# A change to a kernel

A Trainium2 kernel in raw Bass. Each change is traced through the code before it is run; then its result is given, and at the end why.

## The inputs

From the reference program:

~~~python
D_MODEL = 1024
BATCH = 1
SEQ = 512
DEPTH = 1
HEAD_DIM = 64
RWKV_WIDTH = D_MODEL // 2
RWKV_HEADS = RWKV_WIDTH // HEAD_DIM
DECAY_LORA = 64
ICLR_LORA = 64
RWKV_GN_EPS = 64e-5
NSA_WIDTH = D_MODEL // 4
NSA_HEADS = NSA_WIDTH // HEAD_DIM
N_BRANCH = 3
CMP_BLOCK = 32
CMP_STRIDE = 16
SEL_BLOCK = 64
SEL_TOPK = 16
WINDOW = 512
MEM_LEN = 256
MEM_WIDTH = D_MODEL // 4
MEM_HEADS = 4
MEM_HEAD_DIM = MEM_WIDTH // MEM_HEADS
MIX_WIDTH = RWKV_WIDTH + NSA_WIDTH + MEM_WIDTH
ROPE_THETA = 500000.0
ROPE_DIM = HEAD_DIM // 4
Q_BLOCK = 128
NORM_EPS = 1e-6
NEG_INF = -1e30
FORCE_SCORE = 1e4
RWKV_SIZES = (RWKV_WIDTH, RWKV_WIDTH, RWKV_WIDTH, RWKV_WIDTH, DECAY_LORA, ICLR_LORA)
NSA_SIZES = (NSA_WIDTH, NSA_WIDTH, NSA_HEADS * N_BRANCH) + (HEAD_DIM,) * 6
MEM_SIZES = (MEM_WIDTH, MEM_WIDTH)
RWKV_COLS = sum(RWKV_SIZES)
NSA_COLS = sum(NSA_SIZES)
MEM_COLS = sum(MEM_SIZES)
IN_COLS = RWKV_COLS + NSA_COLS + MEM_COLS
DEPTH_2 = 2
CHUNK = 64
QBLOCK = 128
EPS = 1e-6
SB_DH = 64
def setup_inputs(seed=0):
    out = dict(first_inputs(seed))
    for name, value in second_inputs(seed + 1).items():
        if name != "x":
            out[name + "_2"] = value
    return out
def setup_inputs(seed=0):
    import zlib
    import numpy as np
    out = dict(_drawn_inputs(seed))
    spreads = {}
    factors = {'rwkv_w_up': 8.0,
     'rwkv_k_k': 3.803,
     'rwkv_ln_w': 3.191,
     'rwkv_ln_b': 6.769,
     'nsa_gate_b': 4.463,
     'nsa_out_g': 2.962,
     'mem_out_g': 2.835,
     'ev_norm_2': 3.02,
     'diff_lq1_2': 8.0,
     'diff_subln_2': 5.265,
     'mla_g_cq_2': 8.0,
     'mla_g_ckv_2': 8.0,
     'od_norm_2': 6.231,
     'xa_norm_2': 8.0,
     'xa_mem_norm_2': 8.0,
     'final_norm_2': 2.845}
    for name, (base, spread) in spreads.items():
        noise = np.random.default_rng([zlib.crc32(name.encode()), seed]).standard_normal(out[name].shape)
        drawn = base * np.exp(spread * noise) if base else spread * noise
        out[name] = jnp.asarray(drawn.astype(out[name].dtype))
    for name, factor in factors.items():
        out[name] = (out[name] * factor).astype(out[name].dtype)
    return out
~~~

## The kernel

This version passes the check below. Parts that the changes do not touch are left out, as marked.

~~~python
from contextlib import ExitStack
from itertools import zip_longest
import concourse.bass as bass
from concourse import mybir
F32 = mybir.dt.float32
F32R = mybir.dt.float32r
ALU = mybir.AluOpType
ACT = mybir.ActivationFunctionType
AX = mybir.AxisListType.X
P = 128
T = 512
ND = 8
# ... lines 13 to 32 left out
class Counts:
# ... lines 34 to 44 left out
    def tell(self, eng, *key, frees=None):
        self.n[eng] += 1
        self.at[eng, key] = self.n[eng]
        if frees is not None:
            self.release[frees] = (eng, key)
        return self.sems[eng], 1
    def also(self, eng, *key):
        self.at[eng, key] = self.n[eng]
    def done(self, eng, *key):
        return self.sems[eng], 0 if self.counting else self.at[eng, key]
# ... lines 55 to 63 left out
    def take(self, *key, bank=None):
        if bank is None:
            bank = self.which[self.turn % len(self.which)]
            self.turn += 1
        self.prev[key], self.holder[bank], self.where[key] = self.holder.get(bank), key, bank
        return self.banks[bank]
    def clear(self, *key):
        prev = self.prev[key]
        if prev is None or self.counting:
            return self.sems["pe"], 0
        return self.done(self.release[prev][0], *self.release[prev][1])
    def bank(self, *key):
        return self.banks[self.where[key]]
    def unit(self, name, u):
# ... lines 78 to 89 left out
    def take(self, *args, **kwargs):
        return self
class Memory:
    pass
def weave(*lanes):
    lanes = list(lanes)
    while lanes:
        for lane in list(lanes):
            if next(lane, "end") == "end":
                lanes.remove(lane)
def chain(*streams):
    for s in streams:
        yield from s
# ... lines 103 to 108 left out
def tr(pe, M, out, in_):
    n = in_.shape[0]
    return pe.transpose(out, in_, M.C("ident")[0:n, 0:n])
def round_unit(K, M, a, u):
    a.wait_ge(*K.landed(f"raw{u % 4}", u // 4 + 1))
    if u >= 3:
        a.wait_ge(*K.done("pe", "unit", u - 3))
    a.activation(M.wr[u % 3][:, 0:1024], M.raw[u % 4], ACT.Copy).then_inc(*K.tell("act", "hi", u))
# ... lines 117 to 125 left out
def weight_lo(K, M, v):
    u = K.next_unit("dve") + 2
    if u < len(K.units):
        rest_unit(K, M, v, u)
def dense(K, M, pe, key, name, unit, hi, lo, nk=8, m=(0, 128), n=T, wk=0, fresh=None, same=None, last=True, k0=0,
          inside=None, order=None, at=6):
    u = K.unit(name, unit) if same is None else same
    w = M.wr[u % 3]
    b = K.take(*key)
    out = b[0:m[1] - m[0], 0:n]
    pe.wait_ge(*K.clear(*key))
    pe.wait_ge(*K.done("dve", "lo", u))
    order = order or range(nk)
    for k in order:
        w_hi = w[:, (wk + k) * 128 + m[0]:(wk + k) * 128 + m[1]]
        w_lo = w[:, 1024 + (wk + k) * 128 + m[0]:1024 + (wk + k) * 128 + m[1]]
        if fresh is not None:
            pe.wait_ge(*K.done("dve", *fresh, "lo", k0 + k))
        if inside is not None and k == at:
            inside()
        mm(pe, out, w_hi, hi[k], k == order[0], False)
        mm(pe, out, w_hi, lo[k], False, False)
        done = mm(pe, out, w_lo, hi[k], False, k == order[-1])
    done.then_inc(*K.tell("pe", *key))
    if last:
        K.also("pe", "unit", u)
    return u
def split_hi(K, M, a, name, i, src, hi, gcol, width=T):
    a.activation(hi, src, ACT.Copy, scale=gcol).then_inc(*K.tell("act", *name, "hi", i))
# ... lines 155 to 158 left out
def square(K, a, name, i, src, acc, tmp, scale=1.0, adds="dve"):
# ... lines 160 to 162 left out
def add_square(K, v, name, i, acc, tmp, adds="dve"):
# ... lines 164 to 167 left out
def stats_tensor(K, M, pe, name, acc, n=T, last=7, ones="ones", adds="dve"):
    b = K.take(*name, "ss")
    pe.wait_ge(*K.clear(*name, "ss"))
    if last:
        pe.wait_ge(*K.done(adds, *name, "sum", last))
    else:
        pe.wait_ge(*K.done("act", *name, "sq", 0))
    mm(pe, b[:, 0:n], M.C(ones), acc, True, True).then_inc(*K.tell("pe", *name, "ss"))
# ... lines 176 to 178 left out
    K.table = "log"
# ... lines 180 to 184 left out
def stats_scalar(K, M, a, name, R, d, n=T):
# ... lines 186 to 188 left out
def tanh(K, a, out, in_, scale=1.0, bias=0.0):
    K.table = "exp"
    return a.activation(out, in_, ACT.Tanh, scale=scale, bias=bias)
def evac(K, M, v, key, dst, R, m=128, scale=None):
# ... lines 193 to 200 left out
def turn_tensor(K, M, pe, key, src, m=128):
# ... lines 202 to 205 left out
        done = tr(pe, M, b[:, j * m:j * m + m], src[0:m, j * 128:j * 128 + 128])
    done.then_inc(*K.tell("pe", *key, "t"))
def turn_scalar(K, a, key, dst, m=128):
    a.wait_ge(*K.done("pe", *key, "t"))
    a.activation(dst, K.bank(*key, "t")[:, 0:4 * m], ACT.Copy).then_inc(
        *K.tell("act", *key, "t", frees=(*key, "t")))
class Item:
    def __init__(self, i, nk, prods, outs, gate=None):
        self.i, self.nk, self.prods, self.outs, self.gate = i, nk, prods, outs, gate
class Heads:
    def __init__(self, key, items, scale, ready, values, pr, pt, st, mask=None, first=True):
        self.key, self.items, self.scale, self.ready, self.values = key, items, scale, ready, values
        self.pr, self.pt, self.st, self.mask, self.first = pr, pt, st, mask, first
        self.heads = range(len(items[0].prods))
    def place(self, tiles, n, hh):
        nk = self.items[n].nk
# ... lines 222 to 226 left out
def head_tensor(K, M, pe, h):
    end = len(h.items)
    for step in range(end + 2):
# ... lines 230 to 263 left out
        if 0 <= n < end:
            nk = h.items[n].nk
            pe.wait_ge(*K.done("dve", *h.key, "pr", n))
            for g, group in enumerate(h.banks(n)):
                b = K.take(*h.key, "t", n, g)
                pe.wait_ge(*K.clear(*h.key, "t", n, g))
                for z, hh in enumerate(group):
                    pr = h.place(h.pr, n, hh)
# ... lines 272 to 278 left out
def head_norms(K, v, h):
    w, end = len(h.heads), len(h.items)
    for step in range(end + 2):
        n = step - 1
        if 0 <= n < end:
            item, st = h.items[n], h.st[n % 2]
            v.wait_ge(*K.done("act", *h.key, "e", n, w - 1))
            v.reciprocal(st[:, 6:6 + w], st[:, 4:4 + w]).then_inc(*K.tell("dve", *h.key, "rec", n))
            if item.gate is not None:
                v.wait_ge(*K.own("dve"))
                v.tensor_tensor(st[:, 6:6 + w], st[:, 6:6 + w], item.gate, ALU.mult).then_inc(
                    *K.tell("dve", *h.key, "gate", n))
            v.wait_ge(*K.own("dve"))
            for hh in h.heads:
                pr = h.place(h.pr, n, hh)
                v.tensor_scalar(pr, pr, st[:, 6 + hh:7 + hh], None, ALU.mult).then_inc(
                    *K.tell("dve", *h.key, "pr", n))
        yield
def head_vector(K, M, v, h):
    end = len(h.items)
    for n in range(end + 2):
        if n < end:
            nk, st = h.items[n].nk, h.st[n % 2]
# ... lines 302 to 309 left out
def head_scalar(K, M, a, h):
    end = len(h.items)
    for step in range(end + 2):
        n = step
        if n < end:
            nk, st = h.items[n].nk, h.st[n % 2]
# ... lines 316 to 323 left out
        if 0 <= n < end:
            nk = h.items[n].nk
            if n >= 2:
                a.wait_ge(*K.done("pe", *h.key, "pv", n - 2))
            for g, group in enumerate(h.banks(n)):
                a.wait_ge(*K.done("pe", *h.key, "t", n, g))
                dst = h.pt[n % 2][0][:, 0:len(group) * nk] if len(group) > 1 else h.place(h.pt, n, group[0])
                a.activation(dst, K.bank(*h.key, "t", n, g)[:, 0:len(group) * nk], ACT.Copy).then_inc(
# ... lines 332 to 335 left out
    tanh(K, a, tmp, src, scale=0.5).then_inc(*K.tell("act", *key, "th"))
def silu_vector(K, v, key, src, tmp, dst=None):
# ... lines 338 to 341 left out
def block_norm_tensor(K, M, pe, key, sq):
# ... lines 343 to 345 left out
    mm(pe, b, M.C("blk"), sq, True, True).then_inc(*K.tell("pe", *key, "bn"))
# ... lines 347 to 358 left out
def memory_split_scalar(K, M, a, name, mem, gname, hi, acc, tmp, which=range(ND)):
# ... lines 360 to 362 left out
        square(K, a, name, i, mem[i], acc, tmp, adds="pool")
def memory_split_vector(K, M, v, name, mem, gname, hi, lo, which=range(ND)):
# ... lines 365 to 401 left out
def memory_scalar(K, M, a, name, n, vap, R):
    first = True
    for a0 in range(0, n, 2):
# ... lines 405 to 410 left out
        for u in (a0, a0 + 1):
# ... lines 412 to 415 left out
            a.activation(vap(0, u), b[:, 0:128], ACT.Copy).then_inc(*K.tell("act", *name, "vt0", u))
            a.activation(vap(1, u), b[:, 128:256], ACT.Copy).then_inc(
                *K.tell("act", *name, "vt", u, frees=(*name, "vt", u)))
N0, M0 = ("n", 0), ("m", 0)
def start_tensor(K, M, pe):
# ... lines 421 to 424 left out
    mm(pe, b[:, 0:2], M.C("ones")[0:64, :], M.ls[0:64, 0:2], True, True).then_inc(*K.tell("pe", "lam"))
# ... lines 426 to 507 left out
def masks_vector(K, M, v):
# ... lines 509 to 513 left out
    for q in range(2):
        v.tensor_copy(M.first.eye[half(q), :], M.C("ident")[half(q), half(q)]).then_inc(*K.tell("dve", "eye"))
# ... lines 516 to 535 left out
        done = mm(pe, K.bank(*k, "ti", h)[half(q), c * 64:c * 64 + 64], L.KR(c, 0)[half(h), half(q)],
                  L.a[half(h), at:at + 64], c == 0, True)
# ... lines 538 to 541 left out
        done = tr(pe, M, b[:, c * 128:c * 128 + 128], L.KR(c, 0))
# ... lines 543 to 587 left out
        done = mm(pe, K.bank(*k, "th", h)[half(h), at:at + 64], L.Xt[half(h), at:at + 64],
                  L.Z[half(h), q * 256 + c * 64:q * 256 + c * 64 + 64], c == 0 and q == 0, True)
# ... lines 590 to 604 left out
        done = tr(pe, M, b[:, c * 128:c * 128 + 128], L.TH[:, c * 128:c * 128 + 128])
# ... lines 606 to 670 left out
def inverse_scalar(K, M, a, k, L):
# ... lines 672 to 675 left out
    for l in range(1, 6):
        a.wait_ge(*K.done("pe", *k, "X", l))
        a.activation(L.Xt, K.bank(*k, "X", l), ACT.Copy).then_inc(*K.tell("act", *k, "X", l, frees=(*k, "X", l)))
# ... lines 679 to 686 left out
    for h in range(2):
        a.activation(L.TH[half(h), :], K.bank(*k, "th", h)[half(h), :], ACT.Copy).then_inc(
# ... lines 689 to 693 left out
    for q in range(2):
        a.activation(F4[half(q), :, half(q)], r3(K.bank(*k, "xd")[half(q), :], 8), ACT.Copy).then_inc(
# ... lines 696 to 698 left out
def columns_scalar(K, a, k, L, name):
    a.wait_ge(*K.done("pe", *k, name))
    for z in range(2):
        to = L.KB[z].rearrange("p (j w q) -> p j w q", j=4, w=2)[:, :, 0 if name == "kx" else 1, :]
        a.activation(to, r3(K.bank(*k, name)[:, z * 256:z * 256 + 256], 4), ACT.Copy).then_inc(
            *K.tell("act", *k, name, frees=(*k, name)))
def rwkv_tensor(K, M, pe, i, L):
# ... lines 706 to 718 left out
    pe.wait_ge(*K.clear(*k, "kn"))
    pe.wait_ge(*K.done("act", *k, "kk2"))
    mm(pe, b, M.C("blk"), L.tmp, True, True).then_inc(*K.tell("pe", *k, "kn"))
# ... lines 722 to 729 left out
    mm(pe, b, M.C("blk"), L.tmp, True, True).then_inc(*K.tell("pe", *k, "bon"))
# ... lines 731 to 793 left out
    mm(pe, b, M.C("blk"), L.tmp2, True, True).then_inc(*K.tell("pe", *k, "var"))
# ... lines 795 to 807 left out
        done = mm(pe, out, w[:, 1024 + at:1152 + at], M.hi[0][p], False, p == ND - 1)
# ... lines 809 to 812 left out
    M.begun[u] = n = K.unit("w_out", u)
# ... lines 814 to 826 left out
def out_scalar(K, M, a, places):
    a.wait_ge(*K.done("pe", "rw", 2, "y", 0 if places is HERE else 1))
    for p in places:
        a.wait_ge(*K.done("dve", "Y", 0, ORDER[p]))
        a.activation(M.hi[0][p], M.Y[ORDER[p]], ACT.Copy).then_inc(*K.tell("act", "y", 0, "hi", p))
# ... lines 832 to 843 left out
        done = mm(pe, b[half(h), 0:64], L.bt[:, at], L.B(c, h), False, not c)
# ... lines 845 to 862 left out
def rwkv_vector(K, M, v, i, L):
# ... lines 864 to 873 left out
    for name, x in (("w", L.sg), ("a", L.a)):
        v.wait_ge(*K.done("act", *k, name))
        v.tensor_scalar(x, x, 1.0, 0.5, ALU.add, ALU.mult).then_inc(*K.tell("dve", *k, "sg" + name))
        if name == "w":
            v.wait_ge(*K.own("dve"))
            for c in range(4):
                cs = slice(c * 128, c * 128 + 128)
                v.tensor_tensor_scan(L.S[:, cs], M.C("ones"), L.sg[:, cs], 0.0, ALU.mult, ALU.add).then_inc(
# ... lines 882 to 893 left out
    v.wait_ge(*K.done("pe", *k, "kn"))
    v.tensor_scalar(L.tmp, K.bank(*k, "kn"), 1e-24, 2.0 ** 30, ALU.max, ALU.mult).then_inc(
# ... lines 896 to 899 left out
    v.wait_ge(*K.done("act", *k, "kn"))
# ... lines 901 to 962 left out
def rwkv_scalar(K, M, a, i, L):
# ... lines 964 to 984 left out
    a.wait_ge(*K.done("dve", *k, "kn"))
    a.activation(L.tmp, L.tmp, ACT.Ln).then_inc(*K.tell("act", *k, "lnk"))
    a.wait_ge(*K.own("act"))
    a.activation(L.tmp, L.tmp, ACT.Exp, scale=-0.5).then_inc(*K.tell("act", *k, "kn"))
# ... lines 989 to 994 left out
    for name, dst, scale in (("vt", L.vt, 1.0), ("kt", L.kt, 1.0), ("bt", L.bt, -1.0)):
        a.wait_ge(*K.done("pe", *k, name))
        a.activation(dst, K.bank(*k, name), ACT.Copy, scale=scale).then_inc(*K.tell("act", *k, name, frees=(*k, name)))
# ... lines 998 to 1001 left out
    a.activation(L.AB[0], K.bank(*k, "ab", 0), ACT.Copy).then_inc(*K.tell("act", *k, "ab", 0, frees=(*k, "ab", 0)))
# ... lines 1003 to 1018 left out
def outputs_scalar(K, M, a, k, i, L, z):
# ... lines 1020 to 1022 left out
    a.activation(M.Y[i][:, to], b, ACT.Copy).then_inc(*K.tell("act", *k, "yc", z, frees=(*k, "y", z)))
# ... lines 1024 to 1036 left out
def rope_tensor(K, M, pe, key, rot, src, made):
# ... lines 1038 to 1040 left out
    mm(pe, b, M.C(rot), src, True, True).then_inc(*K.tell("pe", *key, "rot"))
def rope_vector(K, v, key, src, dst, cos, sin, tmp, made=None):
# ... lines 1043 to 1050 left out
    v.tensor_tensor(dst, dst, tmp, ALU.add).then_inc(*K.tell("dve", *key, "rope"))
# ... lines 1052 to 1100 left out
def nsa_vector(K, M, v):
# ... lines 1102 to 1167 left out
    v.tensor_copy(s.mask[:, 384:T], M.C("causal")).then_inc(*K.tell("dve", "mask"))
# ... lines 1169 to 1195 left out
        square(K, a, M0, i, g.mem[i], g.mem_acc, g.mem_tmp, adds="pool")
# ... lines 1197 to 1270 left out
def nsa_heads_scalar(K, M, a, z):
    s = M.nsa
    for hh in range(2):
        h = 2 * z + hh
        a.wait_ge(*K.done("pe", "cpt", h))
        a.activation(s.pt[1][hh][0:31, 0:T], K.bank("cpt", h)[0:31, :], ACT.Copy).then_inc(
# ... lines 1277 to 1324 left out
def mem_heads_scalar(K, M, a, z):
# ... lines 1326 to 1332 left out
    block_norm_square(K, a, ("memy", z), M.Y[6 + z], s.pr[1][0])
    yield
    block_norm_scalar(K, M, a, ("memy", z), s.pr[1][0])
# ... lines 1336 to 1340 left out
def first_layer(rwkv, nsa, heads, out, memory, mem, then=(), norms=()):
    weave(*norms, chain(rwkv(0), rwkv(1)),
          chain(both(chain(nsa(), heads(0), both(out(0), heads(1)), out(1)), chain(memory(), mem(0), mem(1))), then, both(rwkv(2), rwkv(3))))
def widen(K, *banks):
    K.ring(*banks)
    yield from ()
def split_scalar(K, M, a, name, layer, hi, which=range(ND)):
    for i in which:
        a.wait_ge(*K.done("dve", "Y", layer, i) if (layer, i) in M.by_dve else K.done("act", "Y", layer, i))
        a.activation(hi[i], M.Y[i], ACT.Copy).then_inc(*K.tell("act", *name, "hi", i))
def split_vector(K, M, v, name, hi, lo, which=range(ND)):
# ... lines 1352 to 1354 left out
FRONT, BACK = range(4), range(4, ND)
EVEN_BACK, ODD_BACK = (4, 6, 7, 5), (4, 5, 6, 7)
def half_tensor(K, M, pe, key, wname, u, half, hi, lo, unit, fresh=None, order=None):
    rows = (FRONT, BACK)[half]
    return dense(K, M, pe, (*key, half, u), wname, (u // 2 * 2, half), [hi[i] for i in rows], [lo[i] for i in rows],
                 nk=4, wk=u % 2 * 4, same=unit if u % 2 else None, last=u % 2 == 1, fresh=fresh, k0=rows[0],
                 order=order)
def front_tensor(K, M, pe, key, wname, name, hi, lo):
    yield
    unit = None
    for u in range(ND):
        unit = half_tensor(K, M, pe, key, wname, u, 0, hi, lo, unit, name if u == 0 else None)
        yield
def front_vector(K, M, v, key, name, hi, lo):
    split_vector(K, M, v, name, hi, lo, FRONT)
    yield
    for u in range(ND):
        if u % 2 == 0:
            weight_lo(K, M, v)
# ... lines 1374 to 1384 left out
def back_tensor(K, M, pe, key, wname, name, hi, lo, rows):
    unit, order = None, [i - BACK[0] for i in rows]
    for u in range(ND):
        unit = half_tensor(K, M, pe, key, wname, u, 1, hi, lo, unit, name if u == 0 else None, order)
# ... lines 1389 to 1397 left out
def residual_tensor(K, M, pe, key, wname, u0, hi, lo, fresh=None):
    for u in range(ND):
        dense(K, M, pe, (*key, u), wname, u0 + u, hi, lo, fresh=fresh if u == 0 else None)
def residual_vector(K, M, v, key, nxt=None):
    for u in range(ND):
        weight_lo(K, M, v)
# ... lines 1404 to 1408 left out
def back_vector(K, M, v, key, nxt):
    for u in range(ND + 1):
        if u % 2 == 0 and u < ND:
            weight_lo(K, M, v)
# ... lines 1413 to 1422 left out
def residual_scalar(K, M, a, key, nxt=None, each=1, adds="dve"):
# ... lines 1424 to 1434 left out
def between_vector(K, M, v):
    g = M.between
    for u in range(ND):
        if u:
            weight_lo(K, M, v)
# ... lines 1440 to 1472 left out
def project(K, M, v, key, dst, scale=None):
    weight_lo(K, M, v)
    if key == ("kr",):
        factors_vector(K, M, v)
    evac(K, M, v, key, dst, M.R, scale=scale)
def diff_tensor(K, M, pe, h, L):
    k, hi, lo = ("df", h), M.hi[1], M.lo[1]
    for n, u in (("q", h), ("k", 4 + h), ("v", 8 + h)):
        dense(K, M, pe, (*k, n), "ev_w_in", u, hi, lo)
# ... lines 1482 to 1485 left out
    for step in range(6):
        i = step
        if i < 4:
            nk = (i + 1) * 128
            for z in range(2):
# ... lines 1491 to 1495 left out
                mm(pe, b[:, 0:nk], L.q[zp, i * 128:i * 128 + 128], L.k[zp, 0:nk], True, True).then_inc(
# ... lines 1497 to 1508 left out
        if 0 <= i < 4:
            b = K.take(*k, "t", i)
            pe.wait_ge(*K.clear(*k, "t", i))
            pe.wait_ge(*K.done("dve", *k, "pr", i))
            for j in range(i + 1):
                done = tr(pe, M, b[:, j * 128:j * 128 + 128], L.pr[i % 2][:, j * 128:j * 128 + 128])
# ... lines 1515 to 1519 left out
    mm(pe, b, M.C("ones"), L.sq, True, True).then_inc(*K.tell("pe", *k, "ss"))
    yield
    yield
def diff_vector(K, M, v, h, L):
# ... lines 1524 to 1530 left out
    for step in range(6):
        i = step
        if i < 4:
            nk, st = (i + 1) * 128, L.st[i % 2]
            v.wait_ge(*K.done("pe", *k, "s", i, 1))
            for z in range(2):
                masked_max(K, v, K.bank(*k, "s", i, z)[:, 0:nk], M.even.dist(i), slope, st[:, 6 + z:7 + z], *k, "nmax", i)
# ... lines 1538 to 1546 left out
def diff_norms(K, M, v, h, L):
    k = ("df", h)
    yield from idle(3)
    for step in range(6):
        i = step - 1
        if 0 <= i < 4:
            nk, st, pr = (i + 1) * 128, L.st[i % 2], L.pr[i % 2]
            v.wait_ge(*K.done("act", *k, "e", i, 1))
            v.reciprocal(st[:, 4:6], st[:, 2:4]).then_inc(*K.tell("dve", *k, "rec", i))
            v.wait_ge(*K.own("dve"))
            v.tensor_tensor(st[:, 5:6], st[:, 5:6], M.ls[:, 4:5], ALU.mult).then_inc(*K.tell("dve", *k, "lam", i))
            v.tensor_scalar(pr[:, 0:nk], pr[:, 0:nk], st[:, 4:5], None, ALU.mult).then_inc(
                *K.tell("dve", *k, "p1", i))
            v.wait_ge(*K.own("dve"))
            v.scalar_tensor_tensor(out=pr[:, 0:nk], in0=L.pr2[:, 0:nk], scalar=st[:, 5:6], in1=pr[:, 0:nk],
                                   op0=ALU.mult, op1=ALU.add).then_inc(*K.tell("dve", *k, "pr", i))
        yield
    yield from idle(2)
def diff_scalar(K, M, a, h, L):
# ... lines 1566 to 1570 left out
    for step in range(6):
        i = step
        if i < 4:
            nk, st = (i + 1) * 128, L.st[i % 2]
            if i >= 1:
                a.wait_ge(*K.done("dve", *k, "pr", i - 1))
# ... lines 1577 to 1579 left out
            for z, pr in enumerate((L.pr[i % 2], L.pr2)):
                a.activation(pr[:, 0:nk], K.bank(*k, "s", i, z)[:, 0:nk], ACT.Exp, bias=st[:, 6 + z:7 + z],
# ... lines 1582 to 1584 left out
        if 0 <= i < 4:
            nk = (i + 1) * 128
# ... lines 1587 to 1589 left out
            a.activation(L.pt[i % 2][:, 0:nk], K.bank(*k, "t", i)[:, 0:nk], ACT.Copy).then_inc(
# ... lines 1591 to 1594 left out
        yield
    log_table(K, a)
    a.wait_ge(*K.done("pe", *k, "ss"))
    rsqrt(K, a, (*k, "ss"), L.sq, K.bank(*k, "ss"), 1.0 / 128, M.PV("eps6"), (*k, "ss"))
    yield
    yield
MQ, MK = ("mlq",), ("mlk",)
def low_tensor(K, M, pe, name, n):
    stats_tensor(K, M, pe, name, M.acc, last=n - 1)
def mla_tensor(K, M, pe):
    s, hi, lo = M.even, M.hi[1], M.lo[1]
    dense(K, M, pe, ("kr",), "ev_w_in", 15, hi, lo, fresh=EV)
    between_tensor(K, M, pe)
    yield
    rope_tensor(K, M, pe, ("kr",), "rot_m", s.kr, K.done("dve", "kr"))
    yield
    for u in (12, 13):
        dense(K, M, pe, ("low", u), "ev_w_in", u, hi, lo)
    yield
    stats_tensor(K, M, pe, MQ, M.acc, last=1)
    yield
    dense(K, M, pe, ("low", 14), "ev_w_in", 14, hi, lo)
    yield
    stats_tensor(K, M, pe, MK, M.acc, last=0)
    yield
    q_hi, q_lo = [M.hi[0][n] for n in range(2)], [M.lo[0][n] for n in range(2)]
    k_hi, k_lo = [M.hi[0][2]], [M.lo[0][2]]
    unit = None
    for m in range(6):
        if m == 0:
            pe.wait_ge(*K.done("dve", *MQ, "lo", 1))
        unit = dense(K, M, pe, ("uq", m), "uq", m // 4, q_hi, q_lo, nk=2, wk=m % 4 * 2,
                     same=unit if m % 4 else None, last=m in (3, 5))
        yield
    for z in range(2):
        rope_tensor(K, M, pe, ("qrp", z), "rot_m", s.qrp[z], K.done("act", "uq", 4 + z))
        yield
    unit = None
    for h in range(4):
        if h == 0:
            pe.wait_ge(*K.done("dve", *MK, "lo", 0))
        unit = dense(K, M, pe, ("ukn", h), "ukv", 0, k_hi, k_lo, nk=1, wk=h, same=unit, last=False)
        dense(K, M, pe, ("ukv", h), "ukv", 0, k_hi, k_lo, nk=1, wk=4 + h, same=unit, last=h == 3)
        yield
        b = K.take("ukv", h, "t")
        pe.wait_ge(*K.clear("ukv", h, "t"))
        pe.wait_ge(*K.done("act", "ukv", h))
        for j in range(4):
            done = tr(pe, M, b[:, j * 128:j * 128 + 128], s.pr[h % 2][:, j * 128:j * 128 + 128])
        done.then_inc(*K.tell("pe", "ukv", h, "t"))
        yield
def low_vector(K, M, v, name, n, gname, c, hi, lo):
    v.wait_ge(*K.done("act", *name, "R"))
    for i in range(n):
        v.scalar_tensor_tensor(out=c[i], in0=c[i], scalar=M.PV(gname, i), in1=M.even.R, op0=ALU.mult,
                               op1=ALU.mult).then_inc(*K.tell("dve", *name, "c", i))
    for i in range(n):
        v.wait_ge(*K.done("act", *name, "hi", i))
        v.tensor_tensor(lo[i], c[i], hi[i].bitcast(F32), ALU.subtract).then_inc(*K.tell("dve", *name, "lo", i))
def mla_vector(K, M, v):
# ... lines 1655 to 1659 left out
    rope_vector(K, v, ("kr",), s.kr, s.kr, s.cos, s.sin, s.pr[0])
    yield
    for n, u in enumerate((12, 13)):
        project(K, M, v, ("low", u), s.kn[n])
        add_square(K, v, MQ, n, M.acc, M.sq)
    yield
    low_vector(K, M, v, MQ, 2, "g_cq", s.kn[0:2], M.hi[0][0:2], M.lo[0][0:2])
    yield
    project(K, M, v, ("low", 14), s.kn[2])
    yield
    low_vector(K, M, v, MK, 1, "g_ckv", s.kn[2:3], M.hi[0][2:3], M.lo[0][2:3])
    yield
    for m in range(6):
        if m % 4 == 0:
            weight_lo(K, M, v)
        for i in range(m * ND // 6, (m + 1) * ND // 6):
            scale_vector(K, M, v, FIN, "norm_final_g", i, M.between.R)
        yield
    for z in range(2):
        rope_vector(K, v, ("qrp", z), s.qrp[z], s.qrp[z], s.cos, s.sin, s.pr[z], K.done("act", "uq", 4 + z))
        yield
    for h in range(4):
        if h == 0:
            weight_lo(K, M, v)
        yield
        yield
def low_scalar(K, M, a, name, n, d, c, hi):
    stats_scalar(K, M, a, name, M.even.R, d)
    for i in range(n):
        a.wait_ge(*K.done("dve", *name, "c", i))
        a.activation(hi[i], c[i], ACT.Copy).then_inc(*K.tell("act", *name, "hi", i))
def mla_scalar(K, M, a):
    s = M.even
# ... lines 1693 to 1696 left out
    for n, u in enumerate((12, 13)):
        weight_hi(K, M, a)
        a.wait_ge(*K.done("dve", "low", u))
        square(K, a, MQ, n, s.kn[n], M.acc, M.sq)
    yield
    low_scalar(K, M, a, MQ, 2, 256, s.kn[0:2], M.hi[0][0:2])
# ... lines 1703 to 1705 left out
    square(K, a, MK, 0, s.kn[2], M.acc, M.sq)
    yield
    low_scalar(K, M, a, MK, 1, 128, s.kn[2:3], M.hi[0][2:3])
    yield
    for m in range(6):
        if m % 4 == 0:
            weight_hi(K, M, a)
        a.wait_ge(*K.done("pe", "uq", m))
        dst = M.Y[4 + m] if m < 4 else s.qrp[m - 4]
        a.activation(dst, K.bank("uq", m), ACT.Copy).then_inc(*K.tell("act", "uq", m, frees=("uq", m)))
        yield
    for z in range(2):
        yield
    for h in range(4):
        if h == 0:
            weight_hi(K, M, a)
        a.wait_ge(*K.done("pe", "ukn", h))
        if h == 0:
            a.wait_ge(*K.done("dve", "qrp", 1, "rope"))
        a.activation(s.kn[h], K.bank("ukn", h), ACT.Copy).then_inc(*K.tell("act", "ukn", h, frees=("ukn", h)))
        a.wait_ge(*K.done("pe", "ukv", h))
        a.activation(s.pr[h % 2], K.bank("ukv", h), ACT.Copy).then_inc(*K.tell("act", "ukv", h, frees=("ukv", h)))
        yield
        a.wait_ge(*K.done("pe", "ukv", h, "t"))
        a.activation(s.vn[h], K.bank("ukv", h, "t"), ACT.Copy).then_inc(
            *K.tell("act", "ukv", h, "t", frees=("ukv", h, "t")))
        yield
def mla_head(M, h, L):
    s = M.even
    hp = slice((h % 2) * 64, (h % 2) * 64 + 64)
    v3 = r3(s.vn[h], 4)
    items = [Item(i, i * 128 + 128,
                  [[(M.Y[4 + h][:, i * 128:i * 128 + 128], s.kn[h][:, 0:i * 128 + 128]),
                    (s.qrp[h // 2][hp, i * 128:i * 128 + 128], s.kr[hp, 0:i * 128 + 128])]],
                  [[(("mlo", h), 0, lambda j: v3[:, j, :])]]) for i in range(4)]
    return Heads(("ml", h), items, 192.0 ** -0.5, [("act", "ukn", h), ("dve", "qrp", h // 2, "rope")],
                 [("act", "ukv", h, "t")], [[x] for x in L.pr], [[x] for x in L.pt], L.st, mask=s.cm)
def mla_head_tensor(K, M, pe, h, L):
    K.take("mlo", h, bank=L.bank)
    yield from head_tensor(K, M, pe, mla_head(M, h, L))
def mla_head_vector(K, M, v, h, L):
    yield from head_vector(K, M, v, mla_head(M, h, L))
def mla_head_scalar(K, M, a, h, L):
    for n, _ in enumerate(head_scalar(K, M, a, mla_head(M, h, L))):
        if n == 5:
            a.wait_ge(*K.done("pe", "ml", h, "pv", 3))
            a.activation(M.Y[4 + h], K.bank("mlo", h), ACT.Copy).then_inc(*K.tell("act", "Y", 1, 4 + h, frees=("mlo", h)))
        yield
# ... lines 1754 to 1760 stand in the diff
def cross_head(M, n, h, L):
    s = M.cross
    items = [Item(i, 256, [[(M.Y[2 * h + z][:, i * 128:i * 128 + 128], s.kap(2 * h + z)) for z in range(2)]],
                  [[(("xo", n, h, z), 0, lambda j, z=z: s.vap(j, 2 * h + z)) for z in range(2)]]) for i in range(4)]
    return Heads(("xh", n, h), items, 1.0, [("dve", "xq", n, h, 1), ("dve", "m", n + 1, "k", 2 * h + 1)],
                 [("act", "m", n + 1, "vt", 2 * h + 1)], [[x] for x in L.pr], [[x] for x in L.pt], L.st)
def queries_tensor(K, M, pe, n, h, r, fresh=None):
    for z in range(2):
        dense(K, M, pe, ("xq", n, h, z), f"wq{n}", 2 * h + z, M.hi[r], M.lo[r], fresh=fresh if z == 0 else None)
        if fresh is not None and z == 0:
            stats_tensor(K, M, pe, fresh, M.acc, adds="pool")
def queries_vector(K, M, v, n, h, fresh=None):
    for z in range(2):
        weight_lo(K, M, v)
# ... lines 1775 to 1777 left out
def queries_scalar(K, M, a, n, h, fresh=None):
# ... lines 1779 to 1782 left out
def cross_tensor(K, M, pe, n, h, L, r):
# ... lines 1784 to 1788 left out
    yield from head_tensor(K, M, pe, cross_head(M, n, h, L))
def cross_vector(K, M, v, n, h, L):
# ... lines 1791 to 1793 left out
    yield from head_vector(K, M, v, cross_head(M, n, h, L))
def cross_scalar(K, M, a, n, h, L):
# ... lines 1796 to 1798 left out
    for step, _ in enumerate(head_scalar(K, M, a, cross_head(M, n, h, L))):
        if step == 5:
            a.wait_ge(*K.done("pe", "xh", n, h, "pv", 3))
            for z in range(2):
                a.activation(M.Y[2 * h + z], K.bank("xo", n, h, z), ACT.Copy).then_inc(
                    *K.tell("act", "Y", 2 + 3 * n, 2 * h + z, frees=("xo", n, h, z)))
        yield
def keys_tensor(K, M, pe, n, r):
# ... lines 1807 to 1811 left out
    yield from memory_tensor(K, M, pe, ("m", n + 1), f"wkv{n}", 8, M.mem_hi[1 - r], M.mem_lo[1 - r], s.acc, s.vtmp)
def keys_vector(K, M, v, n, r):
# ... lines 1814 to 1819 left out
    yield from memory_vector(K, M, v, ("m", n + 1), 8, s.kap, s.R, s.vtmp)
def keys_scalar(K, M, a, n, r):
# ... lines 1822 to 1827 left out
    yield from memory_scalar(K, M, a, ("m", n + 1), 8, s.vap, s.R)
# ... lines 1829 to 1837 left out
def cross_layer(M, keys, head, norms=(), split=()):
    A, B = M.cross.lanes
    weave(*norms, keys(), chain(idle(7), head(0, A), head(2, A)), chain(idle(11), head(1, B), head(3, B)), chain(split))
# ... lines 1841 to 1844 left out
def last_sum_tensor(K, M, pe, half):
# ... lines 1846 to 1848 left out
    mm(pe, b[:, 0:256], M.C("ones"), M.acc[:, COLS[half]], True, False)
def last_stats_tensor(K, M, pe, half):
    pe.wait_ge(*K.done("act", *LAST, "sq", 7, half))
    mm(pe, K.bank(*LAST, half, "ss")[:, 0:256], M.C("ones"), M.sq[1][:, COLS[half]], False, True).then_inc(
        *K.tell("pe", *LAST, half, "ss"))
def last_residual_tensor(K, M, pe, key, wname, u0, hi, lo, fresh):
    for u in range(ND - 1):
        dense(K, M, pe, (*key, u), wname, u0 + u, hi, lo, fresh=fresh if u == 0 else None)
    halves = [([x[:, c] for x in hi], [x[:, c] for x in lo]) for c in COLS]
    unit = dense(K, M, pe, (*key, 7, 0), wname, u0 + 7, *halves[0], n=256, last=False)
# ... lines 1859 to 1861 left out
    dense(K, M, pe, (*key, 7, 1), wname, u0 + 7, *halves[1], n=256, same=unit,
# ... lines 1863 to 1875 left out
def last_residual_vector(K, M, v, key):
    for u in range(ND - 1):
        weight_lo(K, M, v)
# ... lines 1879 to 1907 left out
def last_residual_scalar(K, M, a, key):
    for u in range(ND - 1):
# ... lines 1910 to 1912 left out
        if u in POOLED:
            a.activation(M.X[u], M.X[u], ACT.Copy, scale=M.PV("final_norm", u)).then_inc(
# ... lines 1915 to 1920 left out
def mlp_tensor(K, M, pe, n, r):
    name = ("n", 3 + 3 * n)
    for q in range(4):
        for u in range(ND):
            dense(K, M, pe, ("up", n, q, u), f"w1{n}", q * 8 + u, M.hi[r], M.lo[r],
# ... lines 1926 to 1930 left out
def mlp_vector(K, M, v, n, r, nxt):
    name = ("n", 3 + 3 * n)
    hi, lo = M.hi[1 - r], M.lo[1 - r]
    for q in range(4):
        for u in range(ND):
            weight_lo(K, M, v)
# ... lines 1937 to 1949 left out
def mlp_scalar(K, M, a, n, r, nxt):
    name = ("n", 3 + 3 * n)
    hi = M.hi[1 - r]
    for q in range(4):
        for u in range(ND):
# ... lines 1955 to 1963 left out
            a.activation(hi[u], t, ACT.Copy).then_inc(*K.tell("act", "h", n, q, "hi", u))
        if (n, q) == (1, 3):
            last_residual_scalar(K, M, a, ("dn", n, q))
        else:
            residual_scalar(K, M, a, ("dn", n, q), nxt if q == 3 else None)
OD = ("n", 4)
# ... lines 1970 to 1981 stand in the diff
    yield
    turn_tensor(K, M, pe, (*k, "v"), L.w[3])
    v3 = r3(L.v, 4)
    for j in (3, 2, 1, 0):
# ... lines 1986 to 1995 left out
        for hh in range(2):
            b, sp, old = K.bank(*k, "s", j, hh), L.sp[hh][j % 2], L.sp[hh][1 - j % 2]
            pe.wait_ge(*K.done("pool", *k, "sp", j, hh))
            done = mm(pe, b[:, 0:n], M.C("ntri"), sp[:, 0:n], False, j == 3)
            if j < 3:
                if j < 2:
                    pe.wait_ge(*K.done("dve", *k, "run", j + 1, hh))
                done = mm(pe, b[:, 128:n], M.C("nones"), old[:, 0:n - 128], False, True)
# ... lines 2004 to 2015 left out
def sb_vector(K, M, v, z, L):
    k = ("sb", z)
    weight_lo(K, M, v)
    if z == 0:
        v.wait_ge(*K.done("act", *OD, "R"))
    evac(K, M, v, (*k, "q"), L.q, M.R)
# ... lines 2022 to 2027 stand in the diff
        yield
    for j in (3, 2, 1, 0):
        n = T - j * 128
        for hh in range(2):
# ... lines 2032 to 2036 left out
        for hh in range(2):
            b, sp, old = K.bank(*k, "s", j, hh), L.sp[hh][j % 2], L.sp[hh][1 - j % 2]
            v.wait_ge(*K.done("pe", *k, "c", j, hh))
            v.tensor_tensor(b[:, 0:128], b[:, 0:128], M.C("sbm"), ALU.add).then_inc(*K.tell("dve", *k, "diag", j, hh))
# ... lines 2041 to 2045 left out
    v.tensor_copy(M.Y[z], K.bank(*k, "o")).then_inc(*K.tell("dve", "Y", 4, z, frees=(*k, "o")))
    yield
def sb_scalar(K, M, a, z, L):
    k = ("sb", z)
    weight_hi(K, M, a)
# ... lines 2051 to 2056 stand in the diff
    yield
    turn_scalar(K, a, (*k, "v"), L.v)
    for j in (3, 2, 1, 0):
        n = T - j * 128
        for hh in range(2):
# ... lines 2062 to 2073 left out
            a.wait_ge(*K.done("dve", *k, "diag", j, hh))
            a.activation(sb_parts(L, hh, j), K.bank(*k, "s", j, hh)[:, 0:n], ACT.Exp).then_inc(
                *K.tell("act", *k, "aw", j, hh, frees=(*k, "s", j, hh)))
        yield
    yield
# ... lines 2079 to 2084 stand in the diff
        for hh in range(2):
            sp = L.sp[hh][j % 2]
            g.wait_ge(*K.done("dve", *k, "sp", j, hh))
            g.affine_select(out=sp[:, 0:128], in_=sp[:, 0:128], compare_op=ALU.is_gt, fill=0.0, base=0,
                            pattern=[[1, 128]], channel_multiplier=-1).then_inc(*K.tell("pool", *k, "sp", j, hh))
        yield
        yield
# ... lines 2092 to 2099 stand in the diff
def even_norms(K, M, v):
# ... lines 2101 to 2107 stand in the diff
            chain(idle(11), head_norms(K, v, cross_head(M, n, 1, B)), idle(1), head_norms(K, v, cross_head(M, n, 3, B))))
def tensor_program(K, M, pe):
    K.ring(*range(6))
    lora_tensor(K, M, pe)
    first_layer(lambda i: rwkv_tensor(K, M, pe, i, M.rwkv[i]), lambda: nsa_tensor(K, M, pe),
# ... lines 2113 to 2133 left out
def vector_program(K, M, v):
# ... lines 2135 to 2144 left out
    even_layer(M, lambda: mla_vector(K, M, v), lambda h, L: mla_head_vector(K, M, v, h, L),
               lambda h, L: diff_vector(K, M, v, h, L),
               front_vector(K, M, v, ("r1",), ("y", 1), M.hi[1], M.lo[1]), even_norms(K, M, v),
               chain(idle(30), early_split_vector(K, M, v, ("y", 1), M.hi[1], M.lo[1], EVEN_BACK)))
    split_vector(K, M, v, ("y", 1), M.hi[1], M.lo[1], EVEN_BACK[-1:])
    back_vector(K, M, v, ("r1", 1), Next(("n", 2), "xa_norm0", M.hi[0], M.lo[0]))
    for n in range(2):
        cross_layer(M, lambda: keys_vector(K, M, v, n, 0), lambda h, L: cross_vector(K, M, v, n, h, L),
                    cross_norms(K, M, v, n), chain(idle(19), cross_split_vector(K, M, v, n)))
        split_vector(K, M, v, ("y", 2 + 3 * n), M.hi[0], M.lo[0], range(6, ND))
        residual_vector(K, M, v, ("rx", n), Next(("n", 3 + 3 * n), f"mlp_norm{n}", M.hi[1], M.lo[1]))
        if n == 0:
            mlp_vector(K, M, v, n, 1, Next(OD, "od_norm", M.hi[1], M.lo[1]))
            sb_layer(M, lambda z, L: sb_vector(K, M, v, z, L),
                     front_vector(K, M, v, ("r4",), ("y", 4), M.hi[1], M.lo[1]),
                     chain(idle(37), early_split_vector(K, M, v, ("y", 4), M.hi[1], M.lo[1], ODD_BACK)))
# ... lines 2161 to 2164 left out
def scalar_program(K, M, a):
# ... lines 2166 to 2173 left out
    even_layer(M, lambda: mla_scalar(K, M, a), lambda h, L: mla_head_scalar(K, M, a, h, L),
               lambda h, L: diff_scalar(K, M, a, h, L),
               front_scalar(K, M, a, 1, ("y", 1), M.hi[1]),
               split=chain(idle(29), early_split_scalar(K, M, a, ("y", 1), 1, M.hi[1], EVEN_BACK)))
    split_scalar(K, M, a, ("y", 1), 1, M.hi[1], EVEN_BACK[-1:])
    residual_scalar(K, M, a, ("r1", 1), Next(("n", 2), "xa_norm0", M.hi[0], M.lo[0]), each=2, adds="pool")
    for n in range(2):
        cross_layer(M, lambda: keys_scalar(K, M, a, n, 0), lambda h, L: cross_scalar(K, M, a, n, h, L),
                    split=chain(idle(18), cross_split_scalar(K, M, a, n)))
        split_scalar(K, M, a, ("y", 2 + 3 * n), 2 + 3 * n, M.hi[0], range(6, ND))
        residual_scalar(K, M, a, ("rx", n), Next(("n", 3 + 3 * n), f"mlp_norm{n}", M.hi[1], M.lo[1]))
        if n == 0:
            mlp_scalar(K, M, a, n, 1, Next(OD, "od_norm", M.hi[1], M.lo[1]))
            sb_layer(M, lambda z, L: sb_scalar(K, M, a, z, L),
                     front_scalar(K, M, a, 4, ("y", 4), M.hi[1]),
                     chain(idle(36), early_split_scalar(K, M, a, ("y", 4), 4, M.hi[1], ODD_BACK)))
# ... lines 2190 to 2262 left out
def build(nc, dram):
    with ExitStack() as ctx:
        def sb(name, cols, dt=F32):
            return ctx.enter_context(nc.sbuf_tensor(name, [P, cols], dt))[:, :]
        M = Memory()
        M.cst, M.pv, omm, st = sb("cst", CN), sb("pv", PN), sb("omm", 40), [sb(f"st{i}", 66) for i in range(16)]
        M.raw = [sb(f"raw{i}", 1024) for i in range(4)]
        M.wr = [sb(f"wr{i}", 2048, F32R) for i in range(3)]
        center = sb("center", 128)
        at = fence_address(nc.sbuf_base)
        sb("tiles", (TILES + 32) * T + 16)
# ... lines 2274 to 2281 left out
        M.C = lambda name: M.cst[:, COFF[name][0]:COFF[name][0] + COFF[name][1]]
        M.PV = lambda name, i=0, n=1: M.pv[:, POFF[name][0] + i:POFF[name][0] + i + n]
        M.omm, M.w0h, M.a0h, M.ls = omm[:, 0:17], omm[:, 17:21], omm[:, 21:25], omm[:, 25:31]
        M.two = omm[:, 31:39]
        M.X, M.Y = tiles("X", 0, 8), tiles("Y", 8, 8)
        M.hi = [[tile(f"hi{r}_{i}", plain(r, i), F32R) for i in range(ND)] for r in range(2)]
        M.lo = [[tile(f"lo{r}_{i}", plain(r, 8 + i), F32R) for i in range(ND)] for r in range(2)]
        M.mem_hi, M.mem_lo = [halves(x[0:4]) for x in M.hi], [halves(x[0:4]) for x in M.lo]
        M.R, M.acc, M.sq = tile("R", 16), tile("acc", 17), tiles("sq", 18, 2)
        M.by_dve = [(0, i) for i in range(8)] + [(1, i) for i in range(4)] + [(4, i) for i in range(8)]
        g = M.first = Memory()
        g.R, g.m512, M.lm2, g.lora, g.wdad = M.R, tile("m512", 17), tiles("lm", 18, 2), tile("lora", 20), tile("wdad", 21)
# ... lines 2294 to 2305 left out
        def pair_tiles(name, n, g_at, xf, s4, y, stats, after=None):
# ... lines 2307 to 2317 left out
            L.A, L.B = (lambda c, h, w=w: L.AB[c // 2].rearrange("p (j w q) -> p j w q", j=4, w=2)[:, c % 2 * 2 + h, w, :]
# ... lines 2319 to 2325 left out
        A = [pair_tiles(f"ra{i}_", [*range(22, 32), 33, 35], 32, 33, range(0, 8), i, st[0]) for i in range(2)]
        late = ("rw", 3, "pg")
        B = pair_tiles("rb_", [plain(1, 8 + i) for i in range(8)] + [36, 37, 42, 38], 39, 20,
                       [plain(0, i) for i in range(8)], 2, st[1], late)
        C = pair_tiles("rc_", [plain(1, i) for i in range(8)] + [40, 41, 43, 44], 45, 42,
                       [plain(0, 8 + i) for i in range(8)], 3, st[12], late)
        M.begun, M.rwkv, M.before = {}, [*A, B, C], [None, 0, None, None]
# ... lines 2333 to 2341 left out
        s.sq, s.pr = s.tmp2, [tiles("nsa_pra", 38, 2), tiles("nsa_prb", 40, 2)]
# ... lines 2343 to 2346 left out
        s.pr, s.pt = [[x] for x in tiles("mem_pr", plain(1, 10), 2)], [[x] for x in tiles("mem_pt", plain(1, 12), 2)]
# ... lines 2348 to 2353 left out
        s.cos, s.sin, s.kr, s.kn, s.vn = (tile("mla_cos", 24), tile("mla_sin", 25), tile("mla_kr", 26),
                                          tiles("mla_kn", 27, 4), tiles("mla_vn", 31, 4))
        s.qrp, s.pr, s.R = tiles("mla_qr", 35, 2), tiles("mla_pr", 37, 2), s.kn[3]
        A, B, C = s.lanes = Memory(), Memory(), Memory()
        A.pr, A.pt, A.st, A.bank = s.pr, [s.cos, s.sin], st[0:2], 5
        for L, name, at_, bank in ((B, "db_", list(range(39, 46)) + [plain(0, 3)], 6),
                                   (C, "dc_", [plain(0, i) for i in (4, 5, 6, 7, 11, 12, 13, 14)], 7)):
            L.q, L.k, L.v, L.pr2 = (tile(name + n, at_[i]) for i, n in enumerate(("q", "k", "v", "p2")))
            L.pr, L.pt = [[tile(f"{name}{n}{i}", at_[j + i]) for i in range(2)] for n, j in (("pr", 4), ("pt", 6))]
# ... lines 2363 to 2371 left out
        for i, L in enumerate(s.lanes):
            L.pr, L.pt = tiles(f"x{i}_pr", 38 + 4 * i, 2), tiles(f"x{i}_pt", 40 + 4 * i, 2)
            L.st, L.banks = st[2 * i:2 * i + 2], (4 + 2 * i, 5 + 2 * i)
        M.mlp_tmp = tiles("mlp", 20, 4)
# ... lines 2376 to 2383 left out
        K = Counts(sems, banks)
# ... lines 2385 to 2446 left out
def _layout(x):
# ... lines 2448 to 2475 left out
    rope = uq[:, :, :, 128:192].reshape(2, 128, 2, 128).transpose(2, 1, 0, 3)
    tiles = np.concatenate([nope, rope, np.zeros((2, 128, 2, 128), f)])
    out["uq"] = np.ascontiguousarray(tiles.reshape(2, 4, 128, 256).transpose(0, 2, 1, 3)).reshape(2, 128, 1024)
    ukv = x["mla_w_ukv_2"][0].reshape(128, 4, 2, 128).transpose(0, 2, 1, 3)
# ... lines 2480 to 2523 left out
~~~

## The check

Each version is built for the chip and then run in the instruction-level simulator with its race detector on. The run must end, and the outputs must be finite and agree with the reference within bounds. A version can fail by a data race, a semaphore race, a deadlock, NaN or inf, wrong values, a read of memory that it has not written, or a refusal by the build. The simulator fills memory that was never written with NaN and refuses most reads of bytes that still belong to an earlier tile. The race detector takes semaphore waits and drains, with what follows from them, as order. Queue order serves between TensorE's matmuls and transposes, except in the row-tile case below; on another engine it does not order a compute instruction's write after an earlier compute instruction's read, whatever the distance. It also counts as data races, when nothing orders them, two engines on one PSUM bank and 32-partition quadrant, reads included; two matmuls from different row tiles of one tiling mode into one bank and quadrant; and two Pool instructions in which different Q7 cores both read or both write the same 16 partitions, the cores being counted from each operand's start partition. A wait on an engine's compute instruction covers its earlier compute instructions. Most reads of SBUF or PSUM bytes last written under another tensor's name are refused, padding included.

## Change 1, to the kernel above

~~~diff
--- before.py
+++ after.py
@@ -1754,7 +1754,7 @@
 def even_layer(M, mla, head, diff, front, norms=(), split=()):
     A, B, C = M.even.lanes
     weave(*norms, chain(mla(), head(0, A), head(1, A)), chain(diff(0, B), diff(2, B), head(2, B)),
-          chain(diff(1, C), diff(3, C), head(3, C)), chain(idle(24), front), chain(split))
+          chain(idle(2), diff(1, C), diff(3, C), head(3, C)), chain(idle(24), front), chain(split))
 def idle(n):
     for _ in range(n):
         yield
@@ -1970,12 +1970,15 @@
 def sb_parts(L, hh, j):
     tile, o = {3: (L.w[hh], 384), 1: (L.w[hh], 0), 2: (L.w[2], hh * 256), 0: (L.w[3 + hh], 0)}[j]
     return tile[:, o:o + T - j * 128]
+AHEAD = (1, 2)
 def sb_tensor(K, M, pe, z, L, r):
     k, hi, lo = ("sb", z), M.hi[r], M.lo[r]
     dense(K, M, pe, (*k, "q"), "sb_w_in", z, hi, lo, fresh=OD if z == 0 else None)
     if z == 0:
         stats_tensor(K, M, pe, OD, M.acc)
     yield
+    if z in AHEAD:
+        yield
     dense(K, M, pe, (*k, "k"), "sb_w_in", 8 + z, hi, lo)
     yield
     dense(K, M, pe, (*k, "v"), "sb_w_in", 16 + z, hi, lo)
@@ -2022,6 +2025,8 @@
     v.wait_ge(*K.own("dve"))
     v.tensor_scalar(L.q, L.q, 0.125, None, ALU.mult).then_inc(*K.tell("dve", *k, "q8"))
     yield
+    if z in AHEAD:
+        yield
     for n, dst in (("k", L.k), ("v", L.w[3])):
         weight_lo(K, M, v)
         evac(K, M, v, (*k, n), dst, M.R)
@@ -2051,6 +2056,8 @@
     if z == 0:
         stats_scalar(K, M, a, OD, M.R, 1024)
     yield
+    if z in AHEAD:
+        yield
     weight_hi(K, M, a)
     yield
     weight_hi(K, M, a)
@@ -2079,6 +2086,8 @@
 def sb_pool(K, g, z, L):
     k = ("sb", z)
     yield
+    if z in AHEAD:
+        yield
     yield
     yield
     for j in (3, 2, 1, 0):
@@ -2092,8 +2101,8 @@
     yield
 def sb_layer(M, sb, front=(), split=()):
     A, B, C = M.sb.lanes
-    weave(chain(sb(0, A), sb(3, A), sb(6, A)), chain(idle(4), sb(1, B), sb(4, B), sb(7, B)),
-          chain(idle(8), sb(2, C), sb(5, C)), chain(idle(31), front), chain(split))
+    weave(chain(sb(0, A), sb(3, A), sb(6, A)), chain(idle(3), sb(1, B), sb(4, B), sb(7, B)),
+          chain(idle(7), sb(2, C), sb(5, C)), chain(idle(31), front), chain(split))
 def first_norms(K, M, v):
     return (chain(idle(7), *(chain(idle(1), head_norms(K, v, nsa_heads(M, z))) for z in range(2))),
             chain(idle(6), *(chain(idle(1), head_norms(K, v, mem_heads(M, z)), idle(3)) for z in range(2))))
@@ -2101,7 +2110,7 @@
     A, B, C = M.even.lanes
     return (chain(idle(22), head_norms(K, v, mla_head(M, 0, A)), head_norms(K, v, mla_head(M, 1, A))),
             chain(diff_norms(K, M, v, 0, B), diff_norms(K, M, v, 2, B), head_norms(K, v, mla_head(M, 2, B))),
-            chain(diff_norms(K, M, v, 1, C), diff_norms(K, M, v, 3, C), head_norms(K, v, mla_head(M, 3, C))))
+            chain(idle(2), diff_norms(K, M, v, 1, C), diff_norms(K, M, v, 3, C), head_norms(K, v, mla_head(M, 3, C))))
 def cross_norms(K, M, v, n):
     A, B = M.cross.lanes
     return (chain(idle(7), head_norms(K, v, cross_head(M, n, 0, A)), idle(1), head_norms(K, v, cross_head(M, n, 2, A))),
~~~

### Trace

1. Hunks in order.
 - `even_layer`: lane C (`diff(1)`, `diff(3)`, `head(3)`) starts two rounds later. It touches the order of weight units, ring banks, lane C tiles and M.Y[3], M.Y[7].
 - `AHEAD = (1, 2)` and `sb_tensor`: an extra yield between the q and k projections of z=1 and z=2.
 - `sb_vector`, `sb_scalar`, `sb_pool`: the same extra yield after the first one.
 - `sb_layer`: idles of 4 and 8 become 3 and 7.
 - `even_norms`: `idle(2)` before lane C's norms.
 No shape, tile address, tell or wait is edited.

2. Rounds of the even layer. `mla_tensor` yields 1+1+1+1+1+1+6+2+8 = 22 times, which agrees with the norms' `idle(22)`. `diff_norms` has 3+6+2 = 11 and a head has 6. Lane A runs head 0 in rounds 22-27 and head 1 in 28-33. Lane B runs diff 0 in 0-10, diff 2 in 11-21 and head 2 in 22-27. Lane C ran 0-10, 11-21, 22-27. It now runs diff 1 in 2-12, diff 3 in 13-23 and head 3 in 24-29. `idle(2)` consumes rounds 0 and 1, and `chain` enters the diff in round 2.

3. Do the norms still align with the lane? They run diff 1 in 2-12, diff 3 in 13-23 and the head norms from 24. `diff_norms` handles i = step-1 after `idle(3)`, so pr(0) is issued in round 2+3+1 = 6. ACT's `a.wait_ge(*K.done("dve", *k, "pr", i - 1))` for i=1 falls in its own step 1, also round 6, and it waits on the DVE. The reciprocal needs the `"e"` that ACT issued in round 5. No wait points forward, so the relative schedule inside lane C is what it was.

4. Does `front`, at `idle(24)`, consume something now issued later? `split_scalar` waits on `K.done("dve", "Y", layer, i)` for i=0..3, because by_dve holds (1,0)..(1,3). Y[3] belongs to diff 3, whose last round is 23. Formerly it was 21. Round 24 follows it in every queue, with one round instead of three to spare. The overwritten hi[1] tiles were read by diff 3's q, k and v denses near round 13. Before the split, ACT's own queue has diff 3's `a.wait_ge(*K.done("pe", *k, "ss"))`, which covers those PE results, so the overwrite remains ordered.

5. Does the early split wait on ACT's own future? Y[7] is written in `mla_head_scalar` at n == 5, so in round 24+5 = 29. The scalar split begins after `idle(29)`, also in round 29, and its order is (4, 6, 7, 5). `weave` steps lane C before `chain(split)`, so even if all the early tiles were split in round 29, the Y[7] copy would precede its wait in the ACT queue. Y[4] and Y[6] come in round 27. Y[5] comes in round 33 and is handled by `EVEN_BACK[-1:]` after the weave. The vector split begins in round 30. This is tight, and the lane order closes it.

6. Do weight units keep their pairing? Units are numbered in the order PE takes them, and the weight calls on ACT and DVE are counters. All engines get the shift through the one `even_layer`, and each lane's weight call sits in the round of its dense. `weight_lo` handles unit n+2, and `round_unit` for n+2 waits on PE unit n-1, which is earlier than dense n. The new interleaving with the mla units changes which weights are at n, but the table follows PE's order in the counting pass. The body of `K.unit` is left out.

7. Storage of lane C. It uses plain(0, 4..7) and plain(0, 11..14), that is hi[0][4..7] and lo[0][3..6]. The mla uses hi[0][0..2] and lo[0][0..2], and lane B takes plain(0,3). These are disjoint. Back-phase writes into hi[0] and lo[0] come only after the weave, and lane C ends in round 29 of 34. Head 3 reads s.kn[3], s.vn[3], s.qrp[1] and M.Y[7], all complete by round 21, and head 0's pt reuses only cos and sin. The assignment of L.sq is left out.

8. PSUM in the even layer. The fixed output banks shown are 5, 6 and 7. Bank 7 now stays held by ("mlo", 3) until round 29. Could a `widen` place 7 in the ring too early, making PE wait for a release that needs its own later pv? The tensor call's arguments are left out. The visible `widen` yields nothing and suits the `then` slot of `first_layer`. Nothing printed shows it in the even layer. Score and transpose banks are released by ACT without a later PE step, so another rotation there does not close a cycle.

9. Rounds of the stick-breaking layer. By `sb_pool` a plain pass has 3+8+1 = 12 rounds. Lane B was 4-15 for z=1. It is now 3-15: q in 3, extra in 4, k in 5, v in 6. Then z=4 starts at 16 as before. Lane C was 8-19 and is now 7-19: q in 7, k in 9, and z=5 at 20. Only the two q projections move, one round earlier. The front at 31 and the splits at 36/37 see unchanged rounds.

10. Are the four engines consistent? PE yields after q, then the extra, then k and v. DVE yields after q8, then the extra, then the loop. ACT has the extra before its second `weight_hi`. Pool has it after its first yield. Each is exactly one. The unit order was A q,k,v, B q4,k5,v6, C q8,k9. It is now B q3,k5,v6, C q7,k9, the same sequence, so no weight slot changes.

11. Does the earlier q take a ring bank still owed a PE operation? An "s" bank is released by ACT's "aw", after PE's "c". Assuming scores in one round and "c" in the next, round 7 takes A s,s, then B v-turn,s,s, then C q: six takes before A's "c" in round 8. A ring of five would lock. Under the same assumption the old schedule already had six: round 11 took B s,s and C turn,s,s, and round 12 began with A's q for z=3, before B's "c". That point is unchanged and ran, so the ring must bear six takes. Round 3 has only A turn,s,s and B q, four. The ring's size and the exact yield are left out.

12. Does the early q overwrite live data? `evac` writes L.q after PE's q, in queue behind the whole MLP. M.R comes through `v.wait_ge(*K.done("act", *OD, "R"))` in round 0 on the same engine. M.hi and M.lo for the layer are awaited by the z=0 dense with `fresh=OD`.

13. Weighing. Every visible wait still points backwards in the issue order. The riskiest access is ACT's early split reading M.Y[7] in round 29, closed by lane C standing before `chain(split)` in `weave`. What remains is a deadlock through ring banks whose lines are not printed. The forecast is a pass, with deadlock the likeliest alternative.

Verdict before the run: it passes the check (chance of passing: 80 in 100).

### Result

The version deadlocked.

~~~text
DeadlockException: Deadlock detected!
simulate(): machine quiescent with 10 timeline(s) still parked — deadlock:
  Core 0: PE waits for DVE, DVE waits for ACT, ACT waits for PE.
  Core 0: PE is stuck at I-4488 (Matmult, kernel.py:111): s_dve (Sem101) is 771 and must be >= 777. DVE I-13578 (TensorTensor, kernel.py:120) would add 1, but DVE is stuck at it; 1041 more instructions would add to it.
  Core 0: DVE is stuck at I-13578 (TensorTensor, kernel.py:120): s_act (Sem102) is 430 and must be >= 431. ACT I-16727 (Activation, kernel.py:116) would add 1, but ACT is stuck at it; 986 more instructions would add to it.
  Core 0: ACT is stuck at I-16727 (Activation, kernel.py:116): s_pe (Sem100) is 388 and must be >= 423. PE I-4488 (Matmult, kernel.py:111) would add 1, but PE is stuck at it; 602 more instructions would add to it.
  Core 0: SP is stuck at I-19438 (DMACopy, kernel.py:2216): s_dve (Sem101) is 771 and must be >= 772. DVE I-13578 (TensorTensor, kernel.py:120) would add 1, but DVE is stuck at it; 1041 more instructions would add to it.
  Core 0: PL is stuck at I-19039 (EventSemaphore, just before kernel.py:167): s_act (Sem102) is 430 and must be >= 522. ACT I-16727 (Activation, k
~~~

## Why change 1 failed

Another version passed the same check. Against the failing version:

~~~diff
--- before.py
+++ after.py
@@ -1599,6 +1599,7 @@
     yield
     yield
 MQ, MK = ("mlq",), ("mlk",)
+BEFORE_UKV = 2
 def low_tensor(K, M, pe, name, n):
     stats_tensor(K, M, pe, name, M.acc, last=n - 1)
 def mla_tensor(K, M, pe):
@@ -1630,19 +1631,22 @@
         rope_tensor(K, M, pe, ("qrp", z), "rot_m", s.qrp[z], K.done("act", "uq", 4 + z))
         yield
     unit = None
-    for h in range(4):
+    yield from idle(BEFORE_UKV)
+    for h in range(5):
         if h == 0:
             pe.wait_ge(*K.done("dve", *MK, "lo", 0))
-        unit = dense(K, M, pe, ("ukn", h), "ukv", 0, k_hi, k_lo, nk=1, wk=h, same=unit, last=False)
-        dense(K, M, pe, ("ukv", h), "ukv", 0, k_hi, k_lo, nk=1, wk=4 + h, same=unit, last=h == 3)
-        yield
-        b = K.take("ukv", h, "t")
-        pe.wait_ge(*K.clear("ukv", h, "t"))
-        pe.wait_ge(*K.done("act", "ukv", h))
-        for j in range(4):
-            done = tr(pe, M, b[:, j * 128:j * 128 + 128], s.pr[h % 2][:, j * 128:j * 128 + 128])
-        done.then_inc(*K.tell("pe", "ukv", h, "t"))
-        yield
+        if h < 4:
+            unit = dense(K, M, pe, ("ukn", h), "ukv", 0, k_hi, k_lo, nk=1, wk=h, same=unit, last=False)
+            dense(K, M, pe, ("ukv", h), "ukv", 0, k_hi, k_lo, nk=1, wk=4 + h, same=unit, last=h == 3)
+        if h:
+            b = K.take("ukv", h - 1, "t")
+            pe.wait_ge(*K.clear("ukv", h - 1, "t"))
+            pe.wait_ge(*K.done("act", "ukv", h - 1))
+            for j in range(4):
+                done = tr(pe, M, b[:, j * 128:j * 128 + 128], s.pr[(h - 1) % 2][:, j * 128:j * 128 + 128])
+            done.then_inc(*K.tell("pe", "ukv", h - 1, "t"))
+        yield
+    yield from idle(3 - BEFORE_UKV)
 def low_vector(K, M, v, name, n, gname, c, hi, lo):
     v.wait_ge(*K.done("act", *name, "R"))
     for i in range(n):
@@ -1678,11 +1682,9 @@
     for z in range(2):
         rope_vector(K, v, ("qrp", z), s.qrp[z], s.qrp[z], s.cos, s.sin, s.pr[z], K.done("act", "uq", 4 + z))
         yield
-    for h in range(4):
-        if h == 0:
-            weight_lo(K, M, v)
-        yield
-        yield
+    yield from idle(BEFORE_UKV)
+    weight_lo(K, M, v)
+    yield from idle(8 - BEFORE_UKV)
 def low_scalar(K, M, a, name, n, d, c, hi):
     stats_scalar(K, M, a, name, M.even.R, d)
     for i in range(n):
@@ -1716,20 +1718,24 @@
         yield
     for z in range(2):
         yield
-    for h in range(4):
+    yield from idle(BEFORE_UKV)
+    for h in range(5):
         if h == 0:
             weight_hi(K, M, a)
-        a.wait_ge(*K.done("pe", "ukn", h))
-        if h == 0:
-            a.wait_ge(*K.done("dve", "qrp", 1, "rope"))
-        a.activation(s.kn[h], K.bank("ukn", h), ACT.Copy).then_inc(*K.tell("act", "ukn", h, frees=("ukn", h)))
-        a.wait_ge(*K.done("pe", "ukv", h))
-        a.activation(s.pr[h % 2], K.bank("ukv", h), ACT.Copy).then_inc(*K.tell("act", "ukv", h, frees=("ukv", h)))
-        yield
-        a.wait_ge(*K.done("pe", "ukv", h, "t"))
-        a.activation(s.vn[h], K.bank("ukv", h, "t"), ACT.Copy).then_inc(
-            *K.tell("act", "ukv", h, "t", frees=("ukv", h, "t")))
-        yield
+        if h:
+            a.wait_ge(*K.done("pe", "ukv", h - 1, "t"))
+            a.activation(s.vn[h - 1], K.bank("ukv", h - 1, "t"), ACT.Copy).then_inc(
+                *K.tell("act", "ukv", h - 1, "t", frees=("ukv", h - 1, "t")))
+        if h < 4:
+            a.wait_ge(*K.done("pe", "ukn", h))
+            if h == 0:
+                a.wait_ge(*K.done("dve", "qrp", 1, "rope"))
+            a.activation(s.kn[h], K.bank("ukn", h), ACT.Copy).then_inc(*K.tell("act", "ukn", h, frees=("ukn", h)))
+            a.wait_ge(*K.done("pe", "ukv", h))
+            a.activation(s.pr[h % 2], K.bank("ukv", h), ACT.Copy).then_inc(
+                *K.tell("act", "ukv", h, frees=("ukv", h)))
+        yield
+    yield from idle(3 - BEFORE_UKV)
 def mla_head(M, h, L):
     s = M.even
     hp = slice((h % 2) * 64, (h % 2) * 64 + 64)
~~~

The cause is the three weight slots, `M.wr[u % 3]`. `round_unit` for u waits on `K.done("pe", "unit", u - 3)`, and `dense` tells that unit only `if last`.

The unit "ukv", U, is opened in round 14 and its `last=h == 3` comes in round 20. Lane C's `diff(3)` now starts in round 13. With one projection per round (likely: its yields are left out, but `diff_norms` has `idle(3)`), its k and v take U+1 and U+2 in rounds 14 and 15.

ACT's look-ahead in round 14 prepares U+3 and waits for PE's end of U: 388 against 423. DVE's low part waits for ACT. In round 15 a PE transpose, likely lane B's, waits for a `"pr"` queued behind that low part on DVE (771 against 777). PE therefore never reaches h=3. The message names this cycle.

Before the change, q, k and v took rounds 11 to 13. U was the newest unit, and U+3 was not asked for until the `front` phase at 24.

The repair's `idle(BEFORE_UKV)` on PE, DVE and ACT opens U in round 16, after lane C's v, and ends it in round 19. `idle(3 - BEFORE_UKV)` and the five-round loop keep the total at 22 rounds. This is a cure. The code's own waits form the cycle, so a chip would hang too.

The trace in hindsight. Step 6 went wrong: "`round_unit` for n+2 waits on PE unit n-1, which is earlier than dense n." It took the opening of a unit for its end. For a unit shared through `same=`, the tell comes with the last dense, here `last=h == 3`, six rounds after the first.

Writing out units by round would have shown it. Step 2 already had mla's 22 rounds, which put ukv at 14, and `diff(3)` at 13. The printed `idle(3)` of `diff_norms` suggests three projection rounds. That places k behind ukv, and its look-ahead U+3 needs U.

Step 6's remark that the new interleaving only changes which weights are at n dismissed the point that mattered. Step 13's "Every visible wait still points backwards" is false for the same reason. Steps 8 and 11 sought the deadlock in PSUM banks, which the message does not involve.

To carry over. When a lane is shifted in a woven schedule with rotating weight slots, list the units in order of opening with the round of their last use. Check that no look-ahead for unit u is queued before work that must finish unit u-3, above all where one unit is shared over several rounds.
